# A change to a kernel

A Trainium2 kernel in raw Bass. Each change is traced through the code before it is run; then its result is given, and at the end why.

## The inputs

From the reference program:

~~~python
D_MODEL = 1024
BATCH = 1
SEQ = 512
DEPTH = 1
GRID_W = 64
PLE_DIM = 256
ATT_HEADS = 8
ATT_KV_HEADS = 2
HEAD_DIM = 128
Q_BLOCK = 128
ROPE_THETA = 10000.0
DN_HEADS = 8
DN_DK = 128
DN_DV = 128
CONV_K = 5
CHUNK = 64
EPS = 1e-6
ATT_W = ATT_HEADS * HEAD_DIM
KV_W = ATT_KV_HEADS * HEAD_DIM
DN_KW = DN_HEADS * DN_DK
DN_VW = DN_HEADS * DN_DV
IN_SIZES = (ATT_W, KV_W, KV_W, ATT_W,
            DN_KW, DN_KW, DN_VW, 2 * DN_HEADS, 2 * DN_HEADS, DN_VW,
            D_MODEL, D_MODEL)
IN_W = ATT_W + 2 * KV_W + ATT_W + 2 * DN_KW + DN_VW + 4 * DN_HEADS + DN_VW + 2 * D_MODEL
CTX_LEN = 256
GLA_HEADS = 4
GLA_DK = 64
GLA_DV = 128
GLA_WIDTH = GLA_HEADS * GLA_DV
GATE_RANK = 16
GATE_NORMALIZER = 16.0
POOL_WINDOWS = (2, 4, 8, 16)
POOL_GROUP = 128
POOL_WIDTH = POOL_GROUP * len(POOL_WINDOWS)
MIX_WIDTH = GLA_WIDTH + POOL_WIDTH
Q_COLS = GLA_HEADS * GLA_DK
K_COLS = GLA_HEADS * GLA_DK
V_COLS = GLA_WIDTH
G_COLS = GLA_WIDTH
A_COLS = 2 * GATE_RANK
OFF_K = Q_COLS
def setup_inputs(seed=0):
    out = dict(first_inputs(seed))
    for name, value in second_inputs(seed + 1).items():
        if name != "x":
            out[name + "_2"] = value
    return out
def setup_inputs(seed=0):
    import zlib
    import numpy as np
    out = dict(_drawn_inputs(seed))
    spreads = {}
    factors = {'q_norm': 7.639,
     'k_norm': 8.0,
     'ple_norm': 3.0,
     'norm1_g_2': 3.633,
     'b_decay_2': 3.991,
     'gla_norm_g_2': 23.201,
     'pool_scale_2': 15.747,
     'dn_norm': 5.037,
     'norm_post': 3.817,
     'norm2_g_2': 8.0}
    for name, (base, spread) in spreads.items():
        noise = np.random.default_rng([zlib.crc32(name.encode()), seed]).standard_normal(out[name].shape)
        drawn = base * np.exp(spread * noise) if base else spread * noise
        out[name] = __import__('jax').numpy.asarray(drawn.astype(out[name].dtype))
    for name, factor in factors.items():
        out[name] = (out[name] * factor).astype(out[name].dtype)
    return out
~~~

## The kernel

This version passes the check below. Parts that the changes do not touch are left out, as marked.

~~~python
import itertools
from contextlib import ExitStack
import numpy as np
import concourse.bass as bass
# ... lines 5 to 10 stand in the diff
P = 128
SEQ, DM = 512, 1024
NT = SEQ // P
KC = DM // P
EPS = 1e-6
HD = 128
# ... lines 17 to 21 left out
CTX = 256
NTC = CTX // P
CH2 = 64
H2, DK2, DV2 = 4, 64, 128
RANK = 16
GATE_NORM = 16.0
# ... lines 28 to 38 left out
CK = 64
NCK = SEQ // CK
C_ID, C_ONE, C_EPS = 0, 128, 256
C_SEL = C_EPS + 4
C_HEAD = C_SEL + 32
C_TA, C_TB, C_SAME = C_HEAD, C_HEAD + P, C_HEAD + 2 * P
# ... lines 45 to 52 stand in the diff
C_PAIR = C_REV + EPG
C_N = C_PAIR + 4
V_PRE, V_DN, V_N1, V_N2, V_GLA, V_PS, V_BADA, V_C, V_CC = 0, 8, 9, 17, 25, 26, 30, 78, 86
V_N = 94
def shape_constants():
    i = np.arange(P)
    p, f = i[:, None], i[None, :]
    c = np.zeros((P, C_N), np.float32)
    c[:, C_ID:C_ID + P] = p == f
    c[:, C_ONE:C_ONE + P] = 1.0
    same = p // CH2 == f // CH2
    up = p < CK
    c[:, C_TA:C_TA + P] = same & np.where(up, p <= f, p >= f)
    c[:, C_TB:C_TB + P] = same & np.where(up, p >= f, p <= f)
    c[:, C_SAME:C_SAME + P] = same
    fc = np.arange(CK)[None, :]
# ... lines 69 to 78 stand in the diff
    c[:, C_IOTA:C_IOTA + CAP] = np.arange(CAP)
    c[:, C_EPS + 3] = np.where(i < P - 1, NOWHERE, 2 * SEQ)
    c[:, C_TOK:C_TOK + 2 * NT] = p + P * (np.arange(2 * NT) // 2) + SEQ * (np.arange(2 * NT) % 2) - NOWHERE
    c[:, C_LT:C_LT + P] = p < f
    c[:, C_REV:C_REV + EPG] = EPG - np.arange(EPG)
    c[:, C_SEL:C_SEL + 32] = p % 32 == np.arange(32)[None, :]
    pair = np.arange(4)[None, :]
    c[:, C_PAIR:C_PAIR + 4] = (p // 64 == pair // 2) & (p % 32 == pair % 2)
    nf = HD // 4
    inv = (np.float32(ROPE_THETA) ** (-np.arange(nf, dtype=np.float32) / np.float32(nf))).astype(np.float32)
    t = np.arange(SEQ)
    ang = np.concatenate([(t // GRID_W).astype(np.float32)[:, None] * inv,
                          (t % GRID_W).astype(np.float32)[:, None] * inv], axis=1)
    rope = np.stack([np.cos(ang), np.sin(ang)], axis=1).astype(np.float32)
    rope = np.ascontiguousarray(rope.reshape(NT, P, 2, HD // 2).transpose(1, 0, 2, 3))
    def mean(n, w):
        m = np.zeros((n, n))
# ... lines 96 to 101 left out
    pool = np.zeros((len(WINDOWS), SEQ, SEQ))
    for g, w in enumerate(WINDOWS):
        pool[g] = (np.kron(mean(SEQ // GRID_W, w), mean(GRID_W, w)) - np.eye(SEQ)).T
    pool = pool.astype(np.float32).reshape(len(WINDOWS), NT, P, SEQ).transpose(2, 0, 1, 3)
    return c, rope, np.ascontiguousarray(pool)
def weight_order():
    blocks, slot_group = [], []
    def stream(key, name, col, n):
        blocks.append((key, name, col, n))
# ... lines 111 to 144 left out
    for key, col in ((("kv2", 0), O2_K), (("kv2", 1), O2_V), (("vp2", 0), O2_V + WC), (("vp2", 1), O2_P),
                     (("g2", 0), O2_G), (("g2", 1), O2_G + WC), (("qp2", 0), O2_Q), (("qp2", 1), O2_P + WC)):
# ... lines 147 to 152 left out
def laid_out(inputs):
# ... lines 154 to 167 left out
    kept = set(a) - {name for name, _, _ in wide} - {"p", "norm_pre", "dn_norm", "norm1_g_2", "norm2_g_2",
# ... lines 169 to 172 left out
class Lane:
    def __init__(self, eng, chain):
        self.eng, self.chain = eng, chain
        self.raised, self.followed = {}, {}
        self.i, self.per, self.at = None, {}, None
    def value(self, table, sem):
        n = table[sem]
        if self.i is None or not self.per.get((id(table), sem), 0):
            return n
        return self.i * self.per[(id(table), sem)] + n
    def did(self, ins, sem=None, also=()):
        sem = self.chain if sem is None else sem
        ins.then_inc(sem, 1)
        self.raised[sem] = self.raised.get(sem, 0) + 1
        self.eng.wait_ge(sem, self.value(self.raised, sem))
        for s in also:
            self.raise_(s)
    def go(self, ins, sem=None):
        sem = self.chain if sem is None else sem
        ins.then_inc(sem, 1)
        self.raised[sem] = self.raised.get(sem, 0) + 1
    def raise_(self, sem, n=1):
        self.raised[sem] = self.raised.get(sem, 0) + n
        self.eng.sem_inc(sem, n)
    def need(self, sem, n=1):
        self.followed[sem] = self.followed.get(sem, 0) + n
        self.eng.wait_ge(sem, self.value(self.followed, sem))
    def enter(self, i, raised, followed):
        self.i = i
        self.per = {}
        for s, n in raised.items():
            self.raised.setdefault(s, 0)
            self.per[(id(self.raised), s)] = n
# ... lines 206 to 208 left out
        self.at = (dict(self.raised), dict(self.followed))
    def done(self):
        self.i, self.per = None, {}
    def leave(self, turns):
        for table, before in ((self.raised, self.at[0]), (self.followed, self.at[1])):
            for s in table:
                per = self.per.get((id(table), s), 0)
                assert table[s] - before.get(s, 0) == per, (s, table[s] - before.get(s, 0), per)
                table[s] = before.get(s, 0) + turns * per
        self.i, self.per = None, {}
def build(nc, a, out, dumps):
    ctx = ExitStack()
    with ctx:
        def sb(name, *shape):
            return ctx.enter_context(nc.sbuf_tensor(name, [P, *shape], F32))
        def sem(name):
            return ctx.enter_context(nc.semaphore(name))
        const = sb("const", C_N)
        ident = const[:, C_ID:C_ID + P]
        ones = const[:, C_ONE:C_ONE + P]
        tri = [const[:, C_TA:C_TA + P], const[:, C_TB:C_TB + P]]
# ... lines 230 to 237 stand in the diff
        spare = const[:, C_EPS + 3:C_EPS + 4]
        fold = const[:, C_SEL:C_SEL + 32]
        fold_pair = const[:, C_PAIR:C_PAIR + 4]
        wslot01 = sb("wslot01", 2, KC * WC)
# ... lines 242 to 264 left out
        top = [0]
        def at(off, *shape):
            n = int(np.prod(shape))
            assert off + n <= ARENA, (off, n)
            top[0] = off + n
            v = arena[:, off:off + n]
            if len(shape) == 1:
                return v
            names = "abcde"[:len(shape)]
            return v.rearrange(f"p ({' '.join(names)}) -> p {' '.join(names)}",
                               **{k: s for k, s in zip(names[1:], shape[1:])})
# ... lines 276 to 294 left out
        top[0] = B + 76 * K
# ... lines 296 to 326 left out
        top[0] = D + 16 * K
# ... lines 328 to 367 left out
        hcT = at(16 * K, KC, CTX)
        ctxt = at(B + 56 * K, NTC, DM)
# ... lines 370 to 377 left out
        g2T = at(B + 8 * K, H2, SEQ)
        catT = at(B + 16 * K, KC, SEQ)
        k2 = at(B + 48 * K, NT + NTC, 256)
        v2 = at(top[0], NT + NTC, 512)
        p2 = at(top[0], NT, 512)
        a2T = at(top[0], SEQ + CTX)
# ... lines 384 to 387 left out
        la = at(top[0], NT + NTC, 512)
        G = top[0]
        pm = at(G, 2, NT, SEQ)
        top[0] = G + 2048
        kst_at = top[0]
        kst = at(top[0], NT + NTC, 512)
        sq4 = at(top[0], H2, SEQ)
# ... lines 395 to 401 stand in the diff
        sprev = at(16 * K, 2, 2, 8, P)
        wo23 = [extra[:, 0:KC * WC].rearrange("p (c n) -> p c n", n=WC), at(24 * K, KC, WC)]
        scm01, scm23 = at(G, 4, SEQ), at(B + 66 * K, 4, SEQ)
        scm = [scm01[:, n] for n in range(4)] + [scm23[:, n] for n in range(4)]
# ... lines 406 to 465 left out
        top[0] = Y + KC * 2 * DE
        wout = [wout01[:, 0], wout01[:, 1], at(top[0], 2, DM), at(top[0], 2, DM)]
        assert top[0] <= after_ygat
        top[0] = after_ygat
# ... lines 470 to 473 left out
        dummy = const[:, 0:DM]
        wout_early = {(RING, 0, 0): gtrow[:, :], (RING, 0, 1): const[:, C_HEAD:C_HEAD + DM],
# ... lines 476 to 499 left out
        psv = ctx.enter_context(nc.psum_tensor("psv", [P, 4, 512], F32))
        pss = ctx.enter_context(nc.psum_tensor("pss", [P, 4, 512], F32))
        names = """chain_v chain_s chain_p phase full_v free_v full_s free_s ld_const ld_vecs ld_rope
            ld_res ld_p ld_ctx ld_small ld_rowf ld_wrt ld_wo silu_z xn_ready hT_ready
            rs_in rs_out atok_ready rope_ready qkT_ready negmax_ready probs_ready probsn_ready pT_ready
            oT_ready oz_ready kT_ready ga_ready ga_step gg_ready gG_ready conv_ready silu_ready
# ... lines 506 to 512 stand in the diff
        s = {n: sem(n) for n in names}
        for n in """mix_kept kk_ready bx_ready be_ready bn_ready bsub_ready rhs_ready ex_ready e_ready cc_ready z_ready
                tte_ready tt_ready vb_ready r_ready vn_ready kdec_ready st_ready o_ready at_pre at_ready sum_ready qs_ready tap_ready rk_in rk_out bt_ready
# ... lines 516 to 529 left out
        for key, name, col, n in blocks:
            if n == 32:
                weights.append((key, a["w_db"].rearrange("p (c n) -> p c n", n=n), KC, n))
                continue
# ... lines 534 to 537 left out
        slot_of, before, turn_of, last = [], [], [], {}
        for end, many in slot_group:
            start = len(slot_of)
            for n in range(start, end):
                own = sum(weights[i][0] == "plep" for i in range(start, n))
                k = 4 if weights[n][0] == "plep" else (n - start - own) % many
                slot_of.append(k)
                before.append(last.get(k, (-1, 0))[0])
                turn_of.append(last.get(k, (-1, 0))[1] + 1)
# ... lines 547 to 629 left out
        def corner_c(v, u, j, n):
            o, c = {U_KV: ((k2, 0), (v2, 0)), U_VP: ((v2, WC), (p2, 0)), U_QP: ((q2tok, 0), (p2, WC))}[u][j]
# ... lines 632 to 634 left out
        def intra_job(n, hg):
            return V_CONV + 27 + 10 * n + (6 if n < NCK - 1 else 0) + hg
        def step_of(n):
            return (0, n) if n < NCK // 2 else (1, NCK - 1 - n)
        def chunk(q, x):
            c = NCK - 1 - q if x else q
            return slice(c * CK, (c + 1) * CK)
        HX = [slice(0, CK), slice(CK, P)]
        def off_block(g, x):
            lower = x == g
            i, j = (32, 0) if lower else (0, 32)
            return slice(x * CK + i, x * CK + i + 32), slice(x * CK + j, x * CK + j + 32), j, i
# ... lines 647 to 654 left out
        def over(v, m):
            return v.unsqueeze(1).broadcast_to([P, m, v.shape[1]])
        def by4(v):
            return v.rearrange("p (h n) -> p h n", h=4)
        S_DECAY = 191
        S_NORM = 225
        def reach(g, t):
            above = WINDOWS[g] // 2
# ... lines 663 to 683 stand in the diff
                b = inv_b[HX[x], g, :]
                rows_ = b.unsqueeze(2).broadcast_to([CK, 32, 32]) if x == g else b.unsqueeze(1).broadcast_to([CK, 32, 32])
                L.did(V.tensor_tensor(o, o, rows_, ALU.mult))
        def ones_of(L, V, g):
# ... lines 688 to 699 left out
        def await_stage(eng, n):
            eng.wait_ge(s["phase"], 3 * n)
            for r, many in stage_products[n].items():
                eng.wait_ge(s["full_" + r], many)
        block = ctx.enter_context(nc.Block())
        @block.tensor
        def _(pe):
# ... lines 707 to 711 left out
            def bank(r):
                n = jobs[r]
                if n >= 4:
                    pe.wait_ge(s["free_" + r], n - 3)
                jobs[r] += 1
                return banks[r][:, n % 4, :]
            def slot(key):
                n = at_slot[0]
                assert weights[n][0] == key, (weights[n][0], key)
# ... lines 721 to 745 left out
            def seven(u, x, part, term, first=False, by_token=False, lower=lambda: None, w=None):
# ... lines 747 to 755 left out
                def half(o, l, r, new, sig):
                    if by_token:
                        l, r = r, l
                    for j in range(2):
                        for c in range(4):
                            m = mm(o[:, j * HALF_T:(j + 1) * HALF_T], l[:, c, j * P:(j + 1) * P], r[:, c, :],
                                   start=new and j == 0 and c == 0, stop=j == 1 and c == 3,
                                   skip_group_check=True)
# ... lines 764 to 917 left out
            def key_query(n):
                g, q = step_of(n)
                o = bank("v")
                for h in range(NH):
                    for x in range(2):
                        ck = chunk(q, x)
# ... lines 924 to 984 left out
            for j in range(24 + 2):
# ... lines 986 to 1018 left out
                if j in KK_AT:
                    pe.wait_ge(s["silu_ready"], NH)
                    for q in KK_AT[j]:
                        o = bank("s")
                        for h in range(NH):
                            for x in range(2):
                                ck = chunk(q, x)
# ... lines 1026 to 1032 left out
            for n in range(NCK):
                more = n + 1 < NCK
                if n:
                    for hg in range(2):
                        pe.wait_ge(s["st_ready"], 4 * (n - 1) + 2 * hg + 2)
# ... lines 1038 to 1087 left out
            for t in range(NTC):
# ... lines 1089 to 1091 left out
            L.need(s["hc_ready"], NTC)
            L.need(s["half_ready"], NTC)
            wk, wv = slot(("kv2", 0)), slot(("kv2", 1))
            for t in range(NTC):
                token_tile("s", wk, t, hcT)
            for t in range(NTC):
                token_tile("s", wv, t, hcT)
            wv1 = slot(("vp2", 0))
            for t in range(NTC):
# ... lines 1101 to 1110 left out
            for src, n in ((h2T, SEQ), (hcT, CTX)):
# ... lines 1112 to 1120 left out
            assert jobs["s"] == S_DECAY, jobs["s"]
            for t in range(NT + NTC):
                mm(bank("s"), a2T[:, t * P:(t + 1) * P], wdec, start=True, stop=True).then_inc(s["full_s"], 1)
            seven(U_QP, h2T, part_c, term_c, by_token=True)
# ... lines 1125 to 1139 stand in the diff
                pe.wait_ge(s["ld_pm", g % 2], 16 * (g // 2 + 1))
                o = bank("v")
                for k in range(NT):
                    lo, hi = reach(g, k)
                    m = mm(o[:, lo:hi], p2[:, k, g * P:(g + 1) * P], pms[g][:, k, lo:hi], start=k == 0,
                           stop=k == NT - 1, skip_group_check=True)
# ... lines 1146 to 1150 left out
            L.need(s["la_ready"], NT + NTC)
# ... lines 1152 to 1169 left out
            def gate_row(c0):
                o = bank("s")
                for c in range(4):
                    m = mm(o[:, c * P:(c + 1) * P], mod[:, 16 + c0 + c, 0:1].broadcast_to([P, P]), ident,
# ... lines 1174 to 1203 stand in the diff
                    for t in range(NT):
                        tk = slice(t * P, (t + 1) * P)
                        m = [mm(o[hh][:, tk], kb[HX[hh], d, m2, tk], qb[HX[hh], d, m2, tk], start=True, stop=True)
# ... lines 1207 to 1227 stand in the diff
            wo2 = [slot(("wo2", 0)), slot(("wo2", 1))] + wo23
            pe.wait_ge(s["ld_wo"], 32)
            def logits(t):
                o = bank("v")
                L.need(s["h3_ready"])
# ... lines 1233 to 1238 left out
            def turn_x3(t):
                L.need(s["x3_raw"])
                turn_features(x3[:, t, :])
            L.need(s["sq2_ready"], H2)
            o = bank("s")
            for h in range(H2):
# ... lines 1245 to 1248 left out
            for b in range(4):
                for c in range(4, KC):
                    mm(first[b][:, 0:WC], catT[:, c, 0:P], wo2[b][:, c, :], start=(c == 4), stop=False)
                if b == 1:
                    L.need(s["o2_ready"])
                    assert jobs["s"] == S_NORM, jobs["s"]
                    for h in range(H2):
                        hq = slice(h * 32, (h + 1) * 32)
                        mm(bank("s"), fold[hq, 0:1].broadcast_to([32, P]), rr[hq, :], start=True, stop=True)\
                            .then_inc(s["full_s"], 1)
            L.need(s["cat_ready"], 4)
            for c in range(2):
                L.need(s["cat_ready"])
                for b in range(4):
                    mm(first[b][:, 0:WC], catT[:, c, 0:P], wo2[b][:, c, :], start=False, stop=False)
            L.need(s["cat_ready"], 2)
# ... lines 1265 to 1346 left out
            with pe.Fori(0, rounds) as r:
                round_v, round_s = [0], [0]
                def vbank():
                    n = v0 + round_v[0]
                    round_v[0] += 1
                    pe.wait_ge(s["free_v"], r * (4 * NP) + (n - 3))
                    return psv[:, n % 4, :]
                def sbank():
                    n = s0 + round_s[0]
                    round_s[0] += 1
                    pe.wait_ge(s["free_s"], r * (2 * NP) + (n - 3))
# ... lines 1358 to 1414 left out
            for t in MASKED:
# ... lines 1416 to 1419 left out
                if t in FOLDED:
                    for n, rows_ in enumerate((x3[:, t, :], ygat[:, 0, t, :], ygat[:, 1, t, :])):
                        if n:
                            pe.wait_ge(s["x3_raw"], NT + n)
# ... lines 1424 to 1429 left out
        def _(sp):
# ... lines 1431 to 1433 left out
            def stream_to(key):
                while True:
                    n = issued[0]
                    k, src, _, _ = weights[n]
                    if before[n] >= 0:
                        r, many = products_by["block", before[n]]
                        sp.wait_ge(s["full_" + r], many)
# ... lines 1441 to 1459 left out
            def save(t):
                sp.wait_ge(s["x3_ready"], t + 1)
                sp.dma_start(xn_dram[t * P:(t + 1) * P, :], x3n[:, t, :]).then_inc(s["ld_tile", t], 16)
                sp.dma_start(x3_dram[t * P:(t + 1) * P, :], x3[:, t, :]).then_inc(s["ld_tile", t], 16)
            def third_pair(t):
                sp.wait_ge(s["ld_tile", t], 48)
                sp.wait_ge(s["half_ready"], 2 * NT + NTC + t + 1)
# ... lines 1467 to 1540 left out
            r, many = products_by["block", len(weights) - 1]
            sp.wait_ge(s["full_" + r], many)
# ... lines 1543 to 1611 left out
        def _(act):
# ... lines 1613 to 1641 left out
            def turned(dst, t, gains, shifts):
                b = full()
                for c in range(4, KC):
                    o, src = dst[:, c, t * P:(t + 1) * P], b[:, (c - 4) * P:(c - 3) * P]
                    g = gains[:, c:c + 1]
                    if shifts is None:
                        ins = A(o, src, ACT.Copy, scale=g)
                    else:
                        ins = A(o, src, ACT.Identity, scale=g, bias=shifts[:, c:c + 1])
# ... lines 1651 to 1654 left out
            act.dma_start(const[:, 0:C_HEAD], a["c_masks"][:, 0:C_HEAD]).then_inc(s["ld_const"], 16)
# ... lines 1656 to 1680 left out
            def other_of(u, n, dst, func, sig=None, corner=corner):
                j, half = ((1, 1), (0, 1), (1, 0))[n]
# ... lines 1683 to 1688 left out
            def head_squares(u, j, n, sig):
                for tile in range(2 * n, 2 * n + 2):
                    for h in range(2 * (SEVEN[u][1] + j), 2 * (SEVEN[u][1] + j) + 2):
                        ins = A(jA[:, (2 * (tile % 2) + h % 2) * HD:(2 * (tile % 2) + h % 2 + 1) * HD], atok[:, tile, h * HD:(h + 1) * HD],
# ... lines 1693 to 1777 left out
            def off_second(n):
# ... lines 1779 to 1781 left out
                for x in range(2):
                    _, jb, _, ic = off_block(g, x)
                    L.did(A(dTT[jb, n % 2, :, ic:ic + 32], b[jb, 0:256].rearrange("p (h n) -> p h n", h=NH), ACT.Copy,
                            scale=-1.0), s["tt_ready"] if x else None, [s["free_s"]] if x else [])
# ... lines 1786 to 1825 left out
            for n in range(NCK):
                more = n + 1 < NCK
                g, q = step_of(n)
                for hg in range(2):
                    if 0 < n:
                        act.wait_ge(s["st_ready"], 4 * (n - 1) + 2 * hg + 2)
# ... lines 1832 to 1835 left out
                if n:
                    for hg in range(2):
# ... lines 1838 to 1840 left out
                        for h in range(hg * 4, hg * 4 + 4):
                            o = dQS[:, h, :] if g else oacc[:, q, h, :]
                            ins = A(o, b[:, (h % 4) * HD:(h % 4 + 1) * HD], ACT.Copy, scale=coef(co_eG, g, q, h))
# ... lines 1844 to 1856 left out
            act.wait_ge(s["vb_ready"], 2 * NCK)
# ... lines 1858 to 1918 left out
            L.did(A(ss[:, 32:32 + NT], ss[:, 32:32 + NT], ACT.Sqrt, bias=eps, scale=1.0 / DM), s["rs_out"])
            for n in range(2, 2 * NTC):
# ... lines 1921 to 1925 left out
            corner_of(U_KV, None, ACT.Copy, corner_c)
# ... lines 1927 to 1931 left out
            corner_of(U_VP, None, ACT.Copy, corner_c)
# ... lines 1933 to 1937 left out
            for t in range(NT + NTC):
                L.need(s["absz_ready"])
                L.did(A(zabs[t], zabs[t], ACT.Exp, scale=-1.0))
            L.need(s["full_s"], NT + NTC)
            seen[0] += NT + NTC
            hold_third(U_QP, held_d)
            for t in range(NT + NTC):
                L.did(A(zabs[t], zabs[t], ACT.Ln, bias=one), s["lz_ready"])
            corner_of(U_QP, None, ACT.Copy, corner_c)
            L.did(A(ss[:, 60:61], eps, ACT.Exp))
            act.sem_inc(s["phase"])
            for n in range(4):
                d, m2 = divmod(n, 2)
                if n == 2:
                    act.wait_ge(s["la_ready"], 4)
                    for j in range(2):
                        evict(q2T[:, j, :], SEQ, "k2_ready", ACT.Copy, scale=DK2 ** -0.5)
# ... lines 1955 to 1967 stand in the diff
            for g in range(4):
                b = full()
                L.did(A(catT[:, 4 + g, :], b, ACT.Copy, scale=cols[:, V_PS + g:V_PS + g + 1]), s["cat_ready"], [s["free_s"]])
# ... lines 1971 to 1976 stand in the diff
                L.did(A(sq4[:, h, :], b, ACT.Square), s["sq2_ready"])
                L.did(A(catT[:, h, :], b, ACT.Copy), s["rt2_ready"], [s["free_s"]])
            evict(rr, SEQ, "rt2_ready", ACT.Sqrt, bias=eps, scale=1.0 / DV2)
            L.need(s["full_s"], H2)
            seen[0] += H2
# ... lines 1982 to 1988 left out
            L.need(s["lg_ready"])
            L.did(A(lexp, lexp, ACT.Exp), s["lexp_ready"])
# ... lines 1991 to 1993 left out
            L.did(A(row_f[:, NP:], b[:, NP:ROUNDS * NP], ACT.Copy), s["lexp_ready"], [s["free_s"]])
# ... lines 1995 to 1999 left out
            def hid_turned(k, job):
                L.need(s["full_s"])
                L.did(A(hidT[:, k, :, :], pss[:, (q0 + job) % 4, 0:2 * P].rearrange("p (c n) -> p c n", c=2),
                        ACT.Copy), None, [s["hidT_ready"], s["free_s"]])
            raised = {s["sil_ready"]: NP, s["hidT_ready"]: NP, s["free_s"]: NP, s["chain_s"]: 2 * NP, s["mask_kept"]: 1}
            followed = {s["full_s"]: 2 * NP, s["sil_used"]: NP, s["mask_turned"]: 1}
            rounds = rounds_of(act)
            with act.Fori(0, rounds) as r:
                L.enter(r, raised, followed)
# ... lines 2009 to 2022 left out
            def root_of(n):
# ... lines 2024 to 2027 left out
                else:
                    act.wait_ge(s["x3_ready"], NT + n + 1 - sum(u in FOLDED for u in END[:n]))
# ... lines 2030 to 2033 left out
            for t in FOLDED:
                act.wait_ge(s["ld_tile", t], 96)
                for k in range(2):
                    ins = A(ygat[:, k, t, :], ygat[:, k, t, :], ACT.Copy, scale=ewt[:, t, k:k + 1])
# ... lines 2038 to 2041 left out
        def _(pool):
            L = Lane(pool, s["chain_p"])
            TT = nc.gpsimd.tensor_tensor
# ... lines 2045 to 2078 left out
            def keys(n, hg):
                g, q = step_of(n)
                if n:
                    pool.wait_ge(s["st_ready"], 4 * (n - 1) + 2 * hg + 2)
# ... lines 2083 to 2198 left out
            last_part(U_KV, part_c)
            nc.gpsimd.memset(wdec, 0.0).then_inc(s["zeroed"], 1)
            for u in range(U_VP, U_QP + 1):
# ... lines 2202 to 2207 stand in the diff
                    bounds_check=SEQ, oob_is_err=False).then_inc(s[f"xg_k{k}"], 16)
            def scatter(k, rows_):
                nc.gpsimd.indirect_dma_start(
                    y_dram, bass.IndirectOffsetOnAxis(ycol[:, k:k + 1], 0), rows_, None,
                    bounds_check=2 * SEQ, oob_is_err=False).then_inc(s[f"st_y{k}"], 16)
            def list_rows(col, k, rows_):
                nc.gpsimd.tensor_copy(col[:, k:k + 1], rows_).then_inc(s["icol_ready"], 1)
# ... lines 2215 to 2231 left out
            later = slice(NP, ROUNDS * NP)
# ... lines 2233 to 2235 left out
            L.did(TT(row_k[:, later], row_k[:, later], row_f[:, later], ALU.add))
# ... lines 2237 to 2239 left out
            L.did(TT(last_in, last_in, ewt, ALU.mult))
            L.did(TT(last_wt, pick[:, :, :, NE - 2:NE], last_in.unsqueeze(3).broadcast_to([P, NT, 2, 2]), ALU.mult))
# ... lines 2242 to 2267 left out
        def _(dve):
# ... lines 2269 to 2284 left out
            def mul(o, x, y, *sig):
                L.did(V.tensor_tensor(o, x, y, ALU.mult), *sig)
            def add(o, x, y, *sig):
                L.did(V.tensor_tensor(o, x, y, ALU.add), *sig)
            def scale(o, x, c, *sig):
# ... lines 2290 to 2412 left out
            dve.wait_ge(s["free_v"], L.raised[s["free_v"]])
# ... lines 2414 to 2533 left out
            def right_side(n, hg, b, also):
                g, q = step_of(n)
                dve.wait_ge(s["vb_ready"], 2 * n + hg + 1)
                for h in range(hg * 4, hg * 4 + 4):
                    ins = V.scalar_tensor_tensor(dVB[:, h, :], b[:, (h % 4) * HD:(h % 4 + 1) * HD],
# ... lines 2539 to 2543 left out
            for n in range(NCK):
# ... lines 2545 to 2560 left out
                if more:
                    for hg in range(2):
                        for x in range(2):
# ... lines 2564 to 2566 left out
                                L.did(V.tensor_copy(state[:, d, hg * 4:hg * 4 + 4, :], by4(b)), s["st_ready"],
                                      [s["free_v"]])
                                continue
                            for h in range(hg * 4, hg * 4 + 4):
                                v = state[:, d, h, :]
                                ins = V.scalar_tensor_tensor(v, v, coef(co[:, 6 + x, :], g, q, h),
# ... lines 2573 to 2726 left out
            dve.wait_ge(s["half_ready"], 2 * NT + NTC)
# ... lines 2728 to 2733 left out
            for c0, n in ((0, SEQ), (SEQ, CTX)):
                b = full()
                L.did(V.tensor_copy(a2T[:, c0:c0 + n], b[:, 0:n]), s["a2_ready"], [s["free_v"]])
# ... lines 2737 to 2741 left out
            for t in range(NT + NTC):
                dve.wait_ge(s["full_s"], S_DECAY + t + 1)
                add(la[:, t, :], pss[:, (S_DECAY + t) % 4, :], bdec, None, [s["free_s"]])
            for t in range(NT + NTC):
                z = la[:, t, :]
                L.did(V.scalar_tensor_tensor(zabs[t], z, -1.0, z, ALU.mult, ALU.max), s["absz_ready"])
            add_second(U_QP, held_d)
            for t in range(NT + NTC):
                L.need(s["lz_ready"])
                z = la[:, t, :]
# ... lines 2752 to 2754 left out
            def decayed(n):
                d, m2 = divmod(n, 2)
                L.need(s["bexp_ready"], 2)
                mul(qb[:, d, m2, :], q2T[:, m2, :], eb[:, n % 2, :])
                mul(kb[:, d, m2, :], k2T[:, m2, :], enb[:, n % 2, :], s["qb_ready"])
            def pooled(g):
                L.did(V.tensor_copy(pmTs[:, g, :], full()), s["mT_ready"], [s["free_v"]])
            def state_keys(t):
# ... lines 2763 to 2768 stand in the diff
            decayed(1)
            decayed(2)
            decayed(3)
            pooled(1)
            for t in STATES[0:4]:
                state_keys(t)
            pooled(2)
            for t in STATES[4:6]:
# ... lines 2777 to 2802 stand in the diff
                L.did(V.scalar_tensor_tensor(o, o, cols[:, V_GLA:V_GLA + 1], g2T[:, h, :], ALU.mult, ALU.mult))
            L.need(s["rt2_ready"])
            L.did(V.reciprocal(rr, rr), s["o2_ready"])
            for h in range(H2):
                dve.wait_ge(s["full_s"], S_NORM + H2)
                mul(catT[:, h, :], catT[:, h, :], pss[:, (S_NORM + h) % 4, :], s["cat_ready"], [s["free_s"]])
# ... lines 2809 to 2811 left out
            def turned_x3(t):
                turned(h3T, t, gain[:, 16:24], None, "h3_ready")
            def logits(t):
                b = full()
                L.did(V.scalar_tensor_tensor(lg[:, t, :], b[:, 0:NG + NE], ss[:, t:t + 1], lshift, ALU.mult, ALU.add),
                      s["free_v"])
# ... lines 2818 to 2820 left out
            for t in range(NT):
                for b2 in range(4):
                    if t and b2 == 2:
                        turned_x3(t - 1)
                    cs = slice(b2 * WC, (b2 + 1) * WC)
                    b = full()
                    mul(tmp, b[:, 0:WC], gtrow[:, cs], s["free_v"])
                    add(x1[:, t, cs], x1[:, t, cs], tmp, s["x3_raw"] if b2 == 3 else None)
# ... lines 2829 to 2832 left out
                if t < NT - 1:
                    norm(t)
                    scale(x3n[:, t, :], x3[:, t, :], ss[:, t:t + 1], s["x3_ready"])
            turned_x3(NT - 1)
            norm(NT - 1)
            scale(x3n[:, NT - 1, :], x3[:, NT - 1, :], ss[:, NT - 1:NT], s["x3_ready"])
# ... lines 2839 to 2862 left out
            L.did(V.tensor_tensor(lexp[:, :, NG], e2, e1, ALU.subtract), s["lg_ready"])
# ... lines 2864 to 2886 left out
            L.did(V.tensor_reduce(tmax[:, 2:3], b[:, NT * NE:(NT + 1) * NE], AXX, ALU.max), s["free_v"])
# ... lines 2888 to 2913 left out
            def to_xe(b, k, h):
                o = xe[:, k, h * 4:h * 4 + 4, :]
                for c in range(4):
                    ins = V.tensor_scalar(o[:, c, :], b[:, c * P:(c + 1) * P], gsp[:, 0, h * 4 + c:h * 4 + c + 1],
# ... lines 2918 to 2931 left out
            raised = {s["hid_ready"]: NP, s["free_v"]: 4 * NP, s["free_s"]: NP, s["sil_used"]: NP, s["xe_ready"]: 2 * NP,
# ... lines 2933 to 3003 left out
~~~

## The check

Each version is built for the chip and then run in the instruction-level simulator with its race detector on. The run must end, and the outputs must be finite and agree with the reference within bounds. A version can fail by a data race, a semaphore race, a deadlock, NaN or inf, wrong values, a read of memory that it has not written, or a refusal by the build. The simulator fills memory that was never written with NaN and refuses most reads of bytes that still belong to an earlier tile. The race detector takes semaphore waits and drains, with what follows from them, as order. Queue order serves between TensorE's matmuls and transposes, except in the row-tile case below; on another engine it does not order a compute instruction's write after an earlier compute instruction's read, whatever the distance. It also counts as data races, when nothing orders them, two engines on one PSUM bank and 32-partition quadrant, reads included; two matmuls from different row tiles of one tiling mode into one bank and quadrant; and two Pool instructions in which different Q7 cores both read or both write the same 16 partitions, the cores being counted from each operand's start partition. A wait on an engine's compute instruction covers its earlier compute instructions. Most reads of SBUF or PSUM bytes last written under another tensor's name are refused, padding included.

## Change 1, to the kernel above

~~~diff
--- before.py
+++ after.py
@@ -5,6 +5,7 @@
 from concourse import mybir
 F32 = mybir.dt.float32
 U32 = mybir.dt.uint32
+I32 = mybir.dt.int32
 ALU = mybir.AluOpType
 ACT = mybir.ActivationFunctionType
 AXX = mybir.AxisListType.X
@@ -45,8 +46,10 @@
 C_TC = C_HEAD + 3 * P
 C_DG = C_TC + 2 * CK
 C_BLE = C_DG + CK
-C_BGE, C_BGT, C_BLT = C_BLE + P, C_BLE + 2 * P, C_BLE + 3 * P
-C_IOTA = C_BLE + 4 * P
+C_BGE, C_BGT = C_BLE + P, C_BLE + 2 * P
+C_SUMS = C_BLE + 3 * P
+GSUM = P + 2
+C_IOTA = C_SUMS + 2 * GSUM
 C_TOK = C_IOTA + CAP
 C_LT = C_TOK + 2 * NT
 C_REV = C_LT + P
@@ -69,10 +72,14 @@
     c[:, C_TC:C_TC + CK] = np.where(up, p % CK <= fc, p % CK >= fc)
     c[:, C_TC + CK:C_TC + 2 * CK] = np.where(up, p % CK >= fc, p % CK <= fc)
     c[:, C_DG:C_DG + CK] = (p % CK) // 32 == fc // 32
-    c[:, C_BLE:C_BLE + P] = same & (p <= f)
-    c[:, C_BGE:C_BGE + P] = same & (p >= f)
-    c[:, C_BGT:C_BGT + P] = same & (p > f)
-    c[:, C_BLT:C_BLT + P] = same & (p < f)
+    c[:, C_BLE:C_BLE + P] = p <= f
+    c[:, C_BGE:C_BGE + P] = p >= f
+    c[:, C_BGT:C_BGT + P] = p > f
+    for d, (sums, half) in enumerate(((p <= f, p < CH2), (p >= f, p >= CH2))):
+        o = C_SUMS + d * GSUM
+        c[:, o:o + P] = sums.astype(np.float32) - half
+        c[:, o + P:o + P + 1] = 1.0
+        c[:, o + P + 1:o + P + 2] = half
     c[:, C_EPS] = EPS
     c[:, C_EPS + 1] = HD * EPS
     c[:, C_EPS + 2] = 1.0
@@ -230,8 +237,10 @@
         same = const[:, C_SAME:C_SAME + P]
         tri64 = [const[:, C_TC + g * CK:C_TC + (g + 1) * CK] for g in range(2)]
         diag32 = const[:, C_DG:C_DG + CK]
-        blk = [const[:, C_BLE:C_BLE + P], const[:, C_BGE:C_BGE + P]]
-        blk_rest = [const[:, C_BGT:C_BGT + P], const[:, C_BLT:C_BLT + P]]
+        kept_both = ctx.enter_context(nc.sbuf_tensor("kept", [P, 2, P], I32))
+        kept = [kept_both[:, d, :] for d in range(2)]
+        sums_of = [const[:, C_SUMS + d * GSUM:C_SUMS + (d + 1) * GSUM] for d in range(2)]
+        rest_of = [const[:, C_BGT:C_BGT + P], const[:, C_LT:C_LT + P]]
         eps = const[:, C_EPS:C_EPS + 1]
         eps128 = const[:, C_EPS + 1:C_EPS + 2]
         one = const[:, C_EPS + 2:C_EPS + 3]
@@ -395,7 +404,7 @@
         top[0] -= H2 * SEQ
         eb = at(top[0], 2, SEQ)
         enb = at(top[0], 2, SEQ)
-        dec2 = at(top[0], 2, 2, 12)
+        dec2 = at(top[0], 2, 2, NT + NTC, 2)
         swork = at(top[0], 2, 2, 2, P)
         qb = at(0, 2, 2, SEQ)
         kb = at(8 * K, 2, 2, SEQ)
@@ -506,7 +515,7 @@
             half_ready row_ready sq_ready on_ready dz_ready mixT_ready sums_ready
             x1_ready x1T_ready x2_ready mod_ready h2_ready hc_ready mT_ready
             k2_ready a2_ready absz_ready lz_ready la_ready bexp_ready qb_ready kexp_ready kst_ready
-            sprev_ready sc_ready o2_ready sq2_ready rt2_ready cat_ready x3_raw x3_ready h3_ready lg_ready
+            sprev_ready sc_ready scm_ready o2_ready sq2_ready rt2_ready cat_ready x3_raw x3_ready h3_ready lg_ready
             lexp_ready ld_out half_win win_used wout_used ld_gs yb_ready hidT_ready sil_ready hid_ready out_ready picked_ready icol_ready rows_saved first_ready
             table_ready index_ready xg_k0 xg_k1 xe_ready st_y0 st_y1
             turns_ready sil_used zeroed dbp_ready mask_turned mask_kept last_ready""".split()
@@ -663,21 +672,16 @@
             below = WINDOWS[g] - 1 - above
             r = P // GRID_W
             return max(0, r * t - below) * GRID_W, min(SEQ // GRID_W, r * t + r + above) * GRID_W
-        def chunk_at(d, n):
-            c = n if n < 4 else n - 4
-            if d:
-                c = (3 if n < 4 else 7) - c
-            return (NT if n < 4 else 0) + c // 2, c % 2
-        def chunk_col(d, n):
-            t, u = chunk_at(d, n)
-            return 2 * t + u
+        def tile_at(d, n):
+            if n < NTC:
+                return NT + (NTC - 1 - n if d else n)
+            return NT + NTC - 1 - n if d else n - NTC
         def state_at(d, m2, n):
-            if n < 4:
+            if n < NTC:
                 return swork[:, n % 2, d, m2, :]
-            if n == 12:
-                return None
-            t, u = chunk_at(d, n)
-            return sprev[:, d, m2, 2 * t + u, :]
+            return sprev[:, d, m2, tile_at(d, n), :]
+        LAST_STATE = NT + NTC - 1
+        DELTA_STATES = 4 * (NCK - 1)
         def scale_rows(eng, L, V, g):
             for x in range(2):
                 o = inv_N[HX[x], g, :, :]
@@ -1125,15 +1129,18 @@
             def decay_sums(n):
                 d, m2 = divmod(n, 2)
                 col = d * 256 + m2 * P
-                for t0, many in ((0, NT), (NT, NTC)):
-                    o = bank("s")
-                    for t in range(many):
-                        m = mm(o[:, t * P:(t + 1) * P], la[:, t0 + t, col:col + P], blk[d], start=True, stop=True)
+                for tiles in (range(NT - 1), range(NT - 1, NT + NTC)):
+                    o, at_ = bank("s"), 0
+                    for t in tiles:
+                        r = sums_of[d] if t < NT else sums_of[d][:, P:]
+                        n_ = GSUM if t < NT else 2
+                        m = mm(o[:, at_:at_ + n_], la[:, t, col:col + P], r, start=True, stop=True)
+                        at_ += n_
                     m.then_inc(s["full_s"], 1)
             def decay_rests(t):
                 o = bank("s")
                 for d in range(2):
-                    m = mm(o[:, d * 256:(d + 1) * 256], blk_rest[d], la[:, t, d * 256:(d + 1) * 256],
+                    m = mm(o[:, d * 256:(d + 1) * 256], rest_of[d], la[:, t, d * 256:(d + 1) * 256],
                            start=True, stop=True)
                 m.then_inc(s["full_s"], 1)
             def pool(g):
@@ -1174,30 +1181,29 @@
                            start=True, stop=True)
                 m.then_inc(s["full_s"], 1)
             L.need(s["k2_ready"])
-            for n in range(12):
-                if n in (0, 4, 6):
+            for n in range(LAST_STATE):
+                if n in (0, 2, 3):
                     L.need(s["kst_ready"], 2)
-                for g in {0: (0, 1), 1: (2,), 2: (3,)}.get(n, ()):
+                for g in {0: (0, 1), 1: (2, 3)}.get(n, ()):
                     pool_out(g)
-                if n in (3, 5):
-                    gate_row(0 if n == 3 else 4)
-                if n == 9:
+                if n in (2, 3):
+                    gate_row(0 if n == 2 else 4)
+                if n == 4:
                     pe.wait_ge(s["ld_wrt"], 32)
                     o = bank("s")
                     product(o[:, 0:NG + NE], [(mod[:, 24 + c, 0:1].broadcast_to([P, P]), wrt[:, c, :])
                                               for c in range(KC)]).then_inc(s["full_s"], 1)
                 for d in range(2):
-                    t, u = chunk_at(d, n)
+                    t = tile_at(d, n)
                     o = bank("v")
-                    tok = slice(u * CH2, (u + 1) * CH2)
                     for m2 in range(2):
                         for hh in range(2):
                             h = 2 * m2 + hh
-                            m = mm(o[HX[hh], m2 * P:(m2 + 1) * P], kst[tok, t, d * 256 + h * 64:d * 256 + (h + 1) * 64],
-                                   v2[tok, t, h * P:(h + 1) * P], start=True, stop=True)
+                            m = mm(o[HX[hh], m2 * P:(m2 + 1) * P], kst[:, t, d * 256 + h * 64:d * 256 + (h + 1) * 64],
+                                   v2[:, t, h * P:(h + 1) * P], start=True, stop=True)
                     m.then_inc(s["full_v"], 1)
-                if n % 2 == 0 and n < 2 * H2:
-                    m2, d = divmod(n // 2, 2)
+                if n < 2 * 2:
+                    m2, d = divmod(n, 2)
                     if n == 0:
                         L.need(s["qb_ready"], 4)
                     o = [bank("v"), bank("v")]
@@ -1207,21 +1213,22 @@
                              for hh in range(2)]
                     for hh in range(2):
                         m[hh].then_inc(s["full_v"], 1)
-            L.need(s["sc_ready"], 2 * H2)
-            L.need(s["sprev_ready"])
             for m2 in range(2):
+                L.need(s["scm_ready"], 2)
                 o = [bank("s"), bank("s")]
+                for hh in range(2):
+                    h = 2 * m2 + hh
+                    for t in range(NT):
+                        tk = slice(t * P, (t + 1) * P)
+                        mm(o[hh][:, tk], v2[:, t, h * P:(h + 1) * P], scm[2 * h][:, tk],
+                           start=t == 0, stop=False, skip_group_check=True)
+                if m2 == 0:
+                    L.need(s["sprev_ready"], 2 * 2 * NT)
                 for d in range(2):
-                    for hh in range(2):
-                        h = 2 * m2 + hh
-                        for t in range(NT):
-                            tk = slice(t * P, (t + 1) * P)
-                            mm(o[hh][:, tk], v2[:, t, h * P:(h + 1) * P], scm[2 * h + d][:, tk],
-                               start=(d == 0 and t == 0), stop=False, skip_group_check=True)
-                    for c in range(8):
-                        ck = slice(c * CH2, (c + 1) * CH2)
-                        m = [mm(o[hh][:, ck], sprev[HX[hh], d, m2, c, :], qb[HX[hh], d, m2, ck], start=False,
-                                stop=(d == 1 and c == 7), skip_group_check=True) for hh in range(2)]
+                    for t in range(NT):
+                        tk = slice(t * P, (t + 1) * P)
+                        m = [mm(o[hh][:, tk], sprev[HX[hh], d, m2, NT + t, :], qb[HX[hh], d, m2, tk], start=False,
+                                stop=(d == 1 and t == NT - 1), skip_group_check=True) for hh in range(2)]
                 for hh in range(2):
                     m[hh].then_inc(s["full_s"], 1)
             products_by["attention", 0] = jobs["s"]
@@ -1955,13 +1962,19 @@
                 b = full()
                 if n >= 2:
                     act.wait_ge(s["qb_ready"], n - 1)
-                L.did(A(eb[:, n % 2, :], b, ACT.Exp, scale=1.0 / GATE_NORM))
-                L.did(A(enb[:, n % 2, :], b, ACT.Exp, scale=-1.0 / GATE_NORM))
-                ends = b.rearrange("p (c i) -> p c i", i=CH2)[:, :, CH2 - 1 if d == 0 else 0]
-                L.did(A(dec2[:, d, m2, 0:8], ends, ACT.Exp, scale=1.0 / GATE_NORM), s["bexp_ready"], [s["free_s"]])
+                b = b[:, 0:(NT - 1) * GSUM].rearrange("p (t i) -> p t i", i=GSUM)
+                most = slice(0, (NT - 1) * P)
+                L.did(A(eb[:, n % 2, most].rearrange("p (t i) -> p t i", i=P), b[:, :, 0:P], ACT.Exp,
+                        scale=1.0 / GATE_NORM))
+                L.did(A(enb[:, n % 2, most].rearrange("p (t i) -> p t i", i=P), b[:, :, 0:P], ACT.Exp,
+                        scale=-1.0 / GATE_NORM))
+                L.did(A(dec2[:, d, m2, 0:NT - 1, :], b[:, :, P:GSUM], ACT.Exp, scale=1.0 / GATE_NORM), s["bexp_ready"],
+                      [s["free_s"]])
                 b = full()
-                ends = b[:, 0:CTX].rearrange("p (c i) -> p c i", i=CH2)[:, :, CH2 - 1 if d == 0 else 0]
-                L.did(A(dec2[:, d, m2, 8:12], ends, ACT.Exp, scale=1.0 / GATE_NORM), s["bexp_ready"], [s["free_s"]])
+                L.did(A(eb[:, n % 2, (NT - 1) * P:], b[:, 0:P], ACT.Exp, scale=1.0 / GATE_NORM))
+                L.did(A(enb[:, n % 2, (NT - 1) * P:], b[:, 0:P], ACT.Exp, scale=-1.0 / GATE_NORM))
+                L.did(A(dec2[:, d, m2, NT - 1:, :].rearrange("p t k -> p (t k)"), b[:, P:P + 2 * (1 + NTC)], ACT.Exp,
+                        scale=1.0 / GATE_NORM), s["bexp_ready"], [s["free_s"]])
             for t in STATES:
                 evict(kst[:, t, :], 512, "kexp_ready", ACT.Exp, scale=1.0 / GATE_NORM)
             L.did(A(ss[:, 60:61], eps, ACT.Sqrt))
@@ -1971,6 +1984,13 @@
             for c0 in (0, 512):
                 evict(gtrow[:, c0:c0 + 512], 512, None)
             evict(lshift, NG + NE, None)
+            for n in range(NTC, NT + NTC):
+                for d in range(2):
+                    t = tile_at(d, n)
+                    act.wait_ge(s["st_ready"], DELTA_STATES + 2 * (n - NTC) + d + 1)
+                    for m2 in range(2):
+                        L.did(A(sprev[:, d, m2, NT + t, :], sprev[:, d, m2, t, :], ACT.Copy,
+                                scale=dec2[:, d, m2, t, 1:2]), s["sprev_ready"])
             L.need(s["qb_ready"], 4)
             for h in range(H2):
                 b = full()
@@ -2202,6 +2222,10 @@
                 parts(u, part_c)
                 last_part(u, part_c)
             pool.sem_inc(s["phase"], 2)
+            for m2 in range(2):
+                L.need(s["sc_ready"], 4)
+                for h in (2 * m2, 2 * m2 + 1):
+                    L.did(TT(scm[2 * h], scm[2 * h], scm[2 * h + 1], ALU.add), s["scm_ready"])
             def gather(k, rows_):
                 nc.gpsimd.indirect_dma_start(
                     xg[:, k, :], None, xn_dram, bass.IndirectOffsetOnAxis(rows_, 0),
@@ -2763,6 +2787,8 @@
                 L.need(s["kexp_ready"])
                 kv = kst[:, t, :].rearrange("p (d n) -> p d n", d=2)
                 mul(kv, kv, k2[:, t, :].unsqueeze(1).broadcast_to([P, 2, 256]), s["kst_ready"])
+            for d, c in enumerate((C_BLE, C_BGE)):
+                L.did(V.tensor_scalar(kept[d], const[:, c:c + P], -1.0, None, ALU.mult))
             dve.wait_ge(s["k2_ready"], 4)
             decayed(0)
             pooled(0)
@@ -2777,26 +2803,21 @@
                 state_keys(t)
             pooled(3)
             L.did(V.memset(swork[:, 0, :, :, :], 0.0))
-            for n in range(12):
+            assert L.raised[s["st_ready"]] == DELTA_STATES, L.raised[s["st_ready"]]
+            for n in range(LAST_STATE):
                 for d in range(2):
                     b = full()
-                    c = chunk_col(d, n)
-                    if n == 11:
-                        L.raise_(s["free_v"])
-                        continue
-                    ins = [V.scalar_tensor_tensor(state_at(d, m2, n + 1), state_at(d, m2, n), dec2[:, d, m2, c:c + 1],
+                    t = tile_at(d, n)
+                    ins = [V.scalar_tensor_tensor(state_at(d, m2, n + 1), state_at(d, m2, n), dec2[:, d, m2, t, 0:1],
                                                   b[:, m2 * P:(m2 + 1) * P], ALU.mult, ALU.add) for m2 in range(2)]
                     L.go(ins[0])
-                    if d:
-                        L.did(ins[1], s["free_v"])
-                    else:
-                        L.go(ins[1], s["free_v"])
-                if n % 2 == 0 and n < 2 * H2:
-                    m2, d = divmod(n // 2, 2)
+                    L.did(ins[1], s["st_ready"] if n + 1 >= NTC else None, [s["free_v"]])
+                if n < 2 * 2:
+                    m2, d = divmod(n, 2)
                     for hh in range(2):
                         b = full()
-                        mul(by4(scm[2 * (2 * m2 + hh) + d]), by4(b), over(blk[d], 4), s["sc_ready"], [s["free_v"]])
-            L.raise_(s["sprev_ready"])
+                        L.did(V.tensor_tensor(by4(scm[2 * (2 * m2 + hh) + d].bitcast(I32)), by4(b.bitcast(I32)),
+                                              over(kept[d], 4), ALU.bitwise_and), s["sc_ready"], [s["free_v"]])
             for h in range(H2):
                 L.need(s["rt2_ready"])
                 o = catT[:, h, :]
~~~

### Trace

1. Hunks in order.
- `I32` is added.
- Constants: `C_BLT` goes and two 130-column `C_SUMS` blocks come in; BLE, BGE and BGT cover the whole tile.
- Build: a new int32 tensor `kept` [P,2,P], plus `sums_of` and `rest_of` (the latter uses `C_LT`).
- `dec2` becomes 2x2x6x2.
- Semaphore `scm_ready` is new.
- `tile_at` and `state_at` replace the chunk helpers; `LAST_STATE` = 5 and `DELTA_STATES` = 28.
- PE: `decay_sums`, `decay_rests`, a state loop of 5 turns, and attention products reading summed `scm` and `sprev[..., NT + t]`.
- ACT: new exponent slices and 16 scaled copies into `sprev`.
- Pool: four adds on `scm`.
- DVE: the masks in `kept`, the state chain raising `st_ready`, and masking by bitwise and.

2. Constants. Relative to `C_HEAD`, `C_BLE` is +576, `C_SUMS` is +960 and `C_IOTA` is +1220 (formerly +1088). `wout_early` overwrites `C_HEAD:C_HEAD+DM`, that is up to +1024. Does it now hit a table needed later? Of the changed tables, only part of `C_SUMS` and the masks lie below +1024, and their readers in the changed lines are `decay_sums`, `decay_rests` and the two `kept` instructions, all before attention. IOTA, TOK and LT stay above. The wait of that load is left out. Const grows by 528 bytes and `kept` takes 1024 bytes; the total cannot be formed.

3. The sums. For d=0, column f is sum(p<=f) minus sum(p<64); column 128 is the tile total and column 129 the first-half sum. For d=1 it is p>=f minus p>=64, and the half is p>=64. The first bank holds tiles 0..2 at 0, 130, 260, ending at 390. The second holds tile 3 at 0..129, then tiles 4 and 5 with two columns each, ending at 134. ACT reads `b[:, 0:390]` as 3x130, then `b[:, 0:P]` and `b[:, P:P+6]`, which is total and half of tiles 3, 4, 5. `dec2[:, d, m2, NT - 1:, :]` is 3x2. The shapes agree, and `dec2` still holds 48 values. Each half raises `bexp_ready` and `free_s` once, as `L.need(s["bexp_ready"], 2)` expects.

4. Algebra. Scores qb·kb cancel the centre. State terms need q·exp(b_f)·S, which is `qb` times exp(half)·S; the ACT copy scales by `dec2[..., t, 1:2]`. The chain scales by `dec2[..., t, 0:1]`, and `kst` uses sums over p>f or p<f of the full tile. All consistent.

5. Tile order. d=0 visits 4, 5, 0, 1, 2, 3; d=1 visits 5, 4, 3, 2, 1, 0. The `kst_ready` waits at n=0, 2, 3 precede tiles {4,5}, {0,3}, {1,2}, the same grouping as the former waits at 0, 4, 6. State 0 is `swork[0]` (memset), state 1 is `swork[1]`, and states 2..5 are in `sprev` slots 0..3. n=4 writes state 5: `sprev[3]` for d=0, `sprev[0]` for d=1. Every slot read was written.

6. `st_ready`. DeltaNet waits end at 4*6+2+2 = 28, and the assertion demands 28. The new loop raises it for n=1..4, both d: 29..36. ACT waits at n=2, d=0 for 29; middle, n=3, d=1, for 32; last, n=5, d=1, for 36. Does 29 cover both m2 halves? `L.go(ins[0])` precedes `ins[1]` on DVE, and the wait covers earlier instructions. DVE alone raises it. Chain counts: n=0 issues `go` and `did` on the chain and waits for both; later unwaited chain increments are followed by the `st_ready` wait before the next instruction.

7. `sprev_ready`: ACT raises 4*2*2 = 16 and PE needs 2*2*NT = 16. These slots NT..7 are in range of 8. ACT writes them while DVE touches slots 0..3 only. ACT's reads of `dec2` come after its own waited writes. Since PE waits for ACT, which waits for 36, later overwriters of `swork` ordered behind attention remain ordered behind DVE.

8. v banks. PE issues d=0, d=1, then two score banks for n<4. DVE calls `full()` in the same order. Total 18 on both sides instead of 32. Each state frees one bank and each score frees one. Later indices use counters such as `v0`; the printed lines hold no fixed v number here. The s order is pool_out 0..3, two gate rows, the shift row, then four attention banks; ACT evicts in that order and the s total is unchanged, so `S_NORM` holds.

9. Deadlock? ACT after the shift row waits for DVE states, and DVE waits for PE state products. PE needs only v banks, `pooled` results and s banks freed by ACT before its copies. PE's first wait beyond is `scm_ready`, from Pool after `sc_ready`. Nothing on DVE's loop waits for Pool or the copies. No cycle.

10. Pool. `sc_ready` gets two per n: n=0,1 for m2=0, n=2,3 for m2=1. Pool needs 4 each time, then adds `scm[2h+1]` into `scm[2h]`, two signals per m2; PE needs 2. All operands are SBUF at partition 0, so each core stays on its own partitions. `scm[odd]` is last read by Pool before `scm_ready`, which PE awaits, so reuse behind the attention products is covered.

11. Masking. `const * -1.0` into int32 gives -1 or 0, both exact. The and has int32 on all operands, one from PSUM and one from SBUF; the Trainium skill's page on DVE scalar operands and raw-bit mode says AND is exact on the 32-bit lane. The output is 4 bytes wide in SBUF. Why not multiply? Above the diagonal the exponent spans up to 128 tokens and may reach inf; an and gives zero, where inf*0 would give NaN. Does `kb` or `qb` overflow? Each centred exponent spans at most 64 tokens, the former bound for `kb`, though `qb` can now exceed q. An overflow needs a mean |la| near 22 over 64 tokens; `b_decay_2` times 3.991 makes that unlikely, but its base draw is left out. Inf in masked PSUM cells never leaves them.

12. PSUM in attention. The first full-K product with start at t==0 clears the bank; other columns overwrite, then the state products accumulate, with hh in separate banks. The Trainium skill's PSUM page says a matmul without `first_mm` overwrites where the bit is clear and adds where it is set. Half-row products for hh=0 and hh=1 never share a bank. State products now use K=128 with M=64 into column halves, all one row tile.

13. Memory reuse. `sq4` overlays `eb`/`enb`, read last by `decayed`, and PE's attention already stands behind `qb_ready`. `scm01` overlays the start of `pm`, whose products ended before `pooled(3)`. Closed.

14. No fault follows from the printed lines. Residual risks are SBUF room, one more semaphore, unseen users of the changed masks, and numeric range. The riskiest new access is PE's read of `sprev[HX[hh], d, m2, NT + t, :]`, closed by `L.need(s["sprev_ready"], 2 * 2 * NT)` against ACT's 16 signals. The forecast is a pass.

Verdict before the run: it passes the check (chance of passing: 84 in 100).

### Result

The version passed the check. It also gave the right result on a Trainium2 chip.

## Why change 1 passed

A near version produced NaN or inf:

~~~text
NonfiniteError: const has 11462 nan elements, 8.74481201171875%
~~~

From that version to this one:

~~~diff
--- before.py
+++ after.py
@@ -238,5 +238,6 @@
         tri64 = [const[:, C_TC + g * CK:C_TC + (g + 1) * CK] for g in range(2)]
         diag32 = const[:, C_DG:C_DG + CK]
-        kept = [const[:, C_BLE:C_BLE + P].bitcast(I32), const[:, C_BGE:C_BGE + P].bitcast(I32)]
+        kept_both = ctx.enter_context(nc.sbuf_tensor("kept", [P, 2, P], I32))
+        kept = [kept_both[:, d, :] for d in range(2)]
         sums_of = [const[:, C_SUMS + d * GSUM:C_SUMS + (d + 1) * GSUM] for d in range(2)]
         rest_of = [const[:, C_BGT:C_BGT + P], const[:, C_LT:C_LT + P]]
~~~

The new masks hold -1 and 0 as int32. -1 is the bit pattern 0xFFFFFFFF, which is a NaN when read as fp32. The near version kept these words in `const` through `.bitcast(I32)`, over the fp32 masks. This version gives them their own tensor `kept_both`, so no fp32 reader of `const` meets them.

The message fits exactly. 11462 elements at 8.74481201171875% means 131072 elements, or 128 x 1024, the shape of `dummy = const[:, 0:DM]`. `C_HEAD` is 292, so `C_BLE` is 868. The view therefore holds all 128 columns of `p <= f`, with 8256 ones, and the first 28 columns of `p >= f`, with 3206. The sum is 11462. The reader is likely that `dummy` view; its use is not printed. The rule comes from the message: the simulator can refuse an fp32 read that holds NaN, even where the mask itself works.

The masking stays sound because `kept`, the PSUM input and `scm` are all viewed as int32. The Trainium skill's page on DVE scalar operands and raw-bit mode says AND is exact on the 32-bit lane, so an inf above the diagonal becomes zero. What the near version would do on the chip is not run.

The trace in hindsight. The forecast was right. Step 11 decided the masking, but no step saw that -1 is an fp32 NaN or asked why `kept` needs its own tensor. Step 2 read `wout_early` against the tables and passed over `dummy = const[:, 0:DM]`. Step 9 is false in "PE needs only v banks, `pooled` results and s banks": PE also waits on `kst_ready`, `k2_ready`, `qb_ready` and `ld_wrt`, none of them raised by the new ACT copies or Pool adds. Step 2 rested on the unprinted wait of the `wout_early` load, step 11 on the unprinted base draw of `b_decay_2`, and step 13 on the unprinted `pms`. The result settles the doubts on space, semaphores and range for the tested inputs.

To carry over. When integer masks of all-ones words are built for a bitwise and, list every fp32 view of the tensor that will hold them, wide dummy operands included, because those words read as NaN.
